# A change to a kernel

A Trainium2 kernel in Tile. Each change is traced through the code before it is run; then its result is given, and at the end why.

## The inputs

From the reference program:

~~~python
D_MODEL = 2048
BATCH = 1
SEQ = 256
DEPTH = 1
MEM_LEN = 256
MIX_W = D_MODEL
LRU_W = MIX_W // 4
LRU_BLOCKS = 4
LRU_CONV = 4
LRU_C = 8.0
ML_W = 3 * MIX_W // 8
ML_HEADS = 4
ML_DH = ML_W // ML_HEADS
ML_QKV_BLOCK = 4
ML_CONV = 4
ML_CHUNK = 128
MO_W = MIX_W - LRU_W - ML_W
MO_HEADS = 6
MO_DH = MO_W // MO_HEADS
MOBA_BLOCK = 256
MOBA_TOPK = 3
MOBA_Q_CHUNK = 16
XA_HEADS = 4
XA_DH = 128
XA_W = XA_HEADS * XA_DH
RMS_EPS = 1e-6
LN_EPS = 1e-5
NEG_INF = -1e30
SPLIT_SIZES = (LRU_W, LRU_W, ML_W, ML_W, ML_W, ML_HEADS, ML_HEADS, MO_W, MO_W, MO_W, MO_W)
IN_COLS = sum(SPLIT_SIZES)
SPLIT_POINTS = tuple(int(v) for v in np.cumsum(SPLIT_SIZES)[:-1])
kernel_name = "hybrid_lru_mlstm_moba_block"
~~~

The reference program's inputs, by name, type and shape:

~~~text
x: float32 [1, 256, 2048]
mem: float32 [1, 256, 2048]
mix_norm_g: float32 [1, 2048]
w_in: float32 [1, 2048, 6408]
lru_conv_w: float32 [1, 4, 512]
lru_conv_b: float32 [1, 512]
lru_wa: float32 [1, 4, 128, 128]
lru_ba: float32 [1, 512]
lru_wx: float32 [1, 4, 128, 128]
lru_bx: float32 [1, 512]
lru_lambda: float32 [1, 512]
ml_conv_w: float32 [1, 4, 768]
ml_conv_b: float32 [1, 768]
ml_wq: float32 [1, 192, 4, 4]
ml_wk: float32 [1, 192, 4, 4]
ml_wv: float32 [1, 192, 4, 4]
ml_bi: float32 [1, 4]
ml_bf: float32 [1, 4]
ml_norm_g: float32 [1, 768]
w_out: float32 [1, 2048, 2048]
xa_norm_g: float32 [1, 2048]
mem_norm_g: float32 [1, 2048]
xa_wq: float32 [1, 2048, 512]
xa_wkv: float32 [1, 2048, 1024]
xa_wo: float32 [1, 512, 2048]
final_norm_g: float32 [2048]
~~~

## The kernel

This version passes the check below.

~~~python
from collections import deque
from contextlib import ExitStack
import concourse.bass as bass
import concourse.tile as tile
from concourse import mybir
from concourse._compat import with_exitstack
from concourse.masks import make_identity
F32 = mybir.dt.float32
F32R = mybir.dt.float32r
AF = mybir.ActivationFunctionType
OP = mybir.AluOpType
AX = mybir.AxisListType
PSUM = bass.MemoryType.PSUM
T = 256
D = 2048
NK = D // 128
ML_DH = 192
RMS_EPS = 1e-6
LN_EPS = 1e-5
SLOPES = [0.25, 0.0625, 0.015625, 0.00390625, 0.5, 0.125]
DH_SCALE = 128 ** -0.5
ML_SCALE = ML_DH ** -0.5
O_LX, O_LZ, O_U, O_O, O_Z, O_IF, O_Q, O_K, O_V, O_MZ = (
    0, 512, 1024, 1792, 2560, 3328, 3336, 4104, 4872, 5640)
def _cols(*starts):
    return [(s, 128) for s in starts]
def _t(off, *tiles):
    return [off + 128 * i for i in tiles]
GROUPS = [
    ("lx", "w_in", "W", "x", _cols(*_t(O_LX, 0, 1, 2, 3))),
    ("u0", "w_in", "W", "x", _cols(*_t(O_U, 0, 1, 2, 3))),
    ("u1", "w_in", "W", "x", _cols(*_t(O_U, 4, 5), *_t(O_LZ, 0, 1))),
    ("o0", "w_in", "X", "x", [(O_O, 384), (O_IF, 8)]),
    ("o1", "w_in", "X", "x", [(O_O + 384, 384)]),
    ("q0", "w_in", "W", "x", _cols(*_t(O_LZ, 2, 3), *_t(O_Q, 0, 1))),
    ("q1", "w_in", "W", "x", _cols(*_t(O_Q, 2, 3, 4, 5))),
    ("k0", "w_in", "W", "x", _cols(*_t(O_K, 0, 1, 2, 3))),
    ("k1", "w_in", "W", "x", _cols(*_t(O_K, 4, 5), *_t(O_Z, 0, 1))),
    ("v0", "w_in", "X", "x", [(O_V, 384)]),
    ("v1", "w_in", "X", "x", [(O_V + 384, 384)]),
    ("z0", "w_in", "W", "x", _cols(*_t(O_Z, 2, 3, 4, 5))),
    ("z1", "w_in", "W", "x", _cols(*_t(O_MZ, 0, 1, 2, 3))),
    ("z2", "w_in", "W", "x", _cols(*_t(O_MZ, 4, 5))),
    ("out0", "w_out", "X", "y", [(0, 512)]),
    ("out1", "w_out", "X", "y", [(512, 512)]),
    ("out2", "w_out", "X", "y", [(1024, 512)]),
    ("out3", "w_out", "X", "y", [(1536, 512)]),
    ("ck", "xa_wkv", "W", "m", _cols(0, 128, 256, 384)),
    ("cq", "xa_wq", "X", "h", [(0, 512)]),
    ("cv", "xa_wkv", "X", "m", [(512, 512)]),
    ("wo0", "xa_wo", "X", "c", [(0, 512)]),
    ("wo1", "xa_wo", "X", "c", [(512, 512)]),
    ("wo2", "xa_wo", "X", "c", [(1024, 512)]),
    ("wo3", "xa_wo", "X", "c", [(1536, 512)]),
]
VEC = [("mix_g", 16), ("xa_g", 16), ("mem_g", 16), ("cw", 16), ("cb", 4), ("ba", 4), ("bx", 4),
       ("lam", 4), ("mcw", 24), ("mcb", 6), ("ng", 6), ("wq", 24), ("wk", 24), ("wv", 24), ("bif", 8)]
VO = {}
_n = 0
for _name, _w in VEC:
    VO[_name] = _n
    _n += _w
NV = _n
def _chunks():
    out, off = [], 0
    for g, (name, mat, kind, act, cols) in enumerate(GROUPS):
        n = sum(c for _, c in cols)
        nk = 4 if mat == "xa_wo" else NK
        for j in range(nk // 2):
            out.append((g, j, n, off))
            off += 2 * 128 * n
    return out, off
CHUNKS, WS_SIZE = _chunks()
@with_exitstack
def kernel_body(ctx: ExitStack, tc: tile.TileContext, xT, memT, x, mem, ws, vec_d, lw_d, fg_d, out):
    nc = tc.nc
    V, S, P, G = nc.vector, nc.scalar, nc.tensor, nc.gpsimd
    cst = ctx.enter_context(tc.tile_pool(name="cst", bufs=1))
    acts = ctx.enter_context(tc.tile_pool(name="acts", bufs=16))
    wraw = ctx.enter_context(tc.tile_pool(name="wraw", bufs=4))
    whl = ctx.enter_context(tc.tile_pool(name="whl", bufs=6))
    stage = ctx.enter_context(tc.tile_pool(name="stage", bufs=2))
    wk = ctx.enter_context(tc.tile_pool(name="wk", bufs=1))
    bdp = ctx.enter_context(tc.tile_pool(name="bdp", bufs=2))
    sm = ctx.enter_context(tc.tile_pool(name="sm", bufs=1))
    accp = ctx.enter_context(tc.tile_pool(name="accp", bufs=2, space=PSUM))
    psp = ctx.enter_context(tc.tile_pool(name="psp", bufs=4, space=PSUM))
    ctx.enter_context(tc.manual_schedule())
    RAW_BUFS, SPLIT_AHEAD = 4, 4
    nps = [0]
    def ps():
        nps[0] += 1
        return psp.tile([128, 512], F32, tag="ps", name=f"ps{nps[0]}")
    def big(tag, *shape):
        n = 1
        for s in shape:
            n *= s
        t = wk.tile([128, 1556], F32, tag=f"w{tag}", name=f"w{tag}")
        v = t[:, :n]
        if len(shape) == 2:
            v = v.rearrange("p (a b) -> p a b", a=shape[0])
        elif len(shape) == 3:
            v = v.rearrange("p (a b c) -> p a b c", a=shape[0], b=shape[1])
        return v
    def small(name, *shape):
        t = sm.tile([128, *shape], F32, name=name, tag=name)
        return t
    def tt(out, a, b, op):
        V.tensor_tensor(out, a, b, op)
    def stt(out, a, s, b, op0, op1):
        V.scalar_tensor_tensor(out, a, s, b, op0=op0, op1=op1)
    raw, hi_w, lo_w = {}, {}, {}
    vec = cst.tile([128, NV], F32, name="vec")
    def vc(name, i, n=1):
        return vec[:, VO[name] + i:VO[name] + i + n]
    def load(i):
        if i >= len(CHUNKS):
            return
        g, j, n, off = CHUNKS[i]
        r = wraw.tile([128, 1024], F32, tag="raw", name=f"raw{i}")
        raw[i] = r
        nc.sync.dma_start(r[:, :2 * n], bass.AP(tensor=ws.tensor, offset=ws.offset + off,
                                                ap=[[2 * n, 128], [1, 2 * n]]))
    def split(i):
        if i >= len(CHUNKS):
            return
        g, j, n, off = CHUNKS[i]
        r = raw.pop(i)
        h = whl.tile([128, 1024], F32R, tag="wh", name=f"wh{i}")
        l = whl.tile([128, 1024], F32R, tag="wl", name=f"wl{i}")
        if GROUPS[g][0] == "cq":
            for kk in range(2):
                sl = slice(kk * n, (kk + 1) * n)
                gk = vc("xa_g", 2 * j + kk)
                S.activation(h[:, sl], r[:, sl], AF.Copy, scale=gk)
                stt(l[:, sl], r[:, sl], gk, h[:, sl].bitcast(F32), OP.mult, OP.subtract)
        else:
            S.activation(h[:, :2 * n], r[:, :2 * n], AF.Copy)
            tt(l[:, :2 * n], r[:, :2 * n], h[:, :2 * n].bitcast(F32), OP.subtract)
        hi_w[i], lo_w[i] = h, l
    act_hi = {"x": [None] * 8, "y": [None] * 8, "m": [None] * 8, "h": [None] * 8, "c": [None] * 2}
    act_lo = {"x": [None] * 8, "y": [None] * 8, "m": [None] * 8, "h": [None] * 8, "c": [None] * 2}
    def act_pair(which, j):
        h = acts.tile([128, 512], F32R, tag="ah", name=f"ah_{which}{j}")
        l = acts.tile([128, 512], F32R, tag="al", name=f"al_{which}{j}")
        act_hi[which][j], act_lo[which][j] = h, l
        return h, l
    staged = {}
    def stage_load(which, src, j):
        if which == "x":
            if j % 3 == 0:
                staged["big"] = big(5 + j // 3, 3, 2, 256)
            t = staged["big"][:, j % 3]
        else:
            t = stage.tile([128, 2, 256], F32, tag="st", name=f"st_{which}{j}")
        staged[which, j] = t
        nc.sync.dma_start(t, src[:, 2 * j:2 * j + 2, :])
    def stage_split(which, gname, j):
        t = staged.pop((which, j))
        h, l = act_pair(which, j)
        for kk in range(2):
            sl = slice(kk * 256, kk * 256 + 256)
            gk = vc(gname, 2 * j + kk)
            S.activation(h[:, sl], t[:, kk, :], AF.Copy, scale=gk)
            stt(l[:, sl], t[:, kk, :], gk, h[:, sl].bitcast(F32), OP.mult, OP.subtract)
    def split_pair(which, j, src):
        h, l = act_pair(which, j)
        S.activation(h, src, AF.Copy)
        tt(l, src, h.bitcast(F32), OP.subtract)
    acc = {}
    def mm(i):
        g, j, n, off = CHUNKS[i]
        name, mat, kind, act, cols = GROUPS[g]
        h, l = hi_w.pop(i), lo_w.pop(i)
        if j == 0:
            acc[g] = accp.tile([128, 2, 512], F32, tag="acc", name=f"acc_{name}")
        a = acc[g]
        xh, xl = act_hi[act][j], act_lo[act][j]
        for kk in range(2):
            first = j == 0 and kk == 0
            last = j == 7 and kk == 1
            if kind == "W":
                mv_h, mv_l = xh[:, kk * 256:kk * 256 + 256], xl[:, kk * 256:kk * 256 + 256]
                for m in range(n // 128):
                    o = a[:, m // 2, (m % 2) * 256:(m % 2) * 256 + 256]
                    sl = slice(kk * n + m * 128, kk * n + m * 128 + 128)
                    P.matmul(o, h[:, sl], mv_h, start=first and m % 2 == 0, stop=False, skip_group_check=True)
                    P.matmul(o, h[:, sl], mv_l, start=False, stop=False, skip_group_check=True)
                    P.matmul(o, l[:, sl], mv_h, start=False, stop=last, skip_group_check=True)
            else:
                mh, ml = h[:, kk * n:kk * n + n], l[:, kk * n:kk * n + n]
                for t in range(2):
                    o = a[:, t, :n]
                    sl = slice(kk * 256 + t * 128, kk * 256 + t * 128 + 128)
                    P.matmul(o, xh[:, sl], mh, start=first, stop=False)
                    P.matmul(o, xh[:, sl], ml, start=False, stop=False)
                    P.matmul(o, xl[:, sl], mh, start=False, stop=last)
    for j in range(2):
        stage_load("x", xT, j)
        if j == 0:
            nc.sync.dma_start(vec, vec_d)
        load(j)
    stage_load("x", xT, 2)
    load(2)
    ident = cst.tile([128, 128], F32, name="ident")
    make_identity(nc, ident)
    ones = cst.tile([128, 256], F32, name="ones")
    V.memset(ones, 1.0)
    lw = big(9, 8, 128)
    def iota_dist(tile_ap, base):
        n = tile_ap.shape[-1]
        G.iota(tile_ap, pattern=[[-1, n]], base=base, channel_multiplier=1, allow_small_or_imprecise_dtypes=True)
        G.affine_select(tile_ap, tile_ap, pattern=[[-1, n]], compare_op=OP.is_ge, fill=1e32, base=base,
                        channel_multiplier=1)
    cmask = small("mask", 384)
    dmask = cst.tile([128, 32, 4], F32, name="dmask")
    bd = {}
    def expand(name):
        t = bdp.tile([128, 6, 128], F32, name=f"bd_{name}", tag="bd")
        bd[name] = t
        for c in range(6):
            G.tensor_tensor(t[:, c, :].rearrange("p (b o) -> p b o", o=4), dmask,
                            vc(name, 4 * c, 4)[:, None, :].to_broadcast([128, 32, 4]), OP.mult)
    def late_consts():
        G.memset(cmask, 0.0)
        for sl, n in ((slice(0, 256), 256), (slice(256, 384), 128)):
            G.affine_select(cmask[:, sl], cmask[:, sl], pattern=[[1, n]], compare_op=OP.is_ge, fill=-1e30, base=0,
                            channel_multiplier=-1)
        G.memset(dmask, 1.0)
        G.affine_select(dmask, dmask, pattern=[[-4, 32], [0, 4]], compare_op=OP.is_ge, fill=0.0, base=0,
                        channel_multiplier=1)
        G.affine_select(dmask, dmask, pattern=[[4, 32], [0, 4]], compare_op=OP.is_ge, fill=0.0, base=3,
                        channel_multiplier=-1)
        expand("wq")
        expand("wk")
    half = small("half", 8)
    V.memset(half, -0.5)
    def rstd_of(out_t, ssq, n, eps):
        V.tensor_scalar(out_t, ssq, 1.0 / n, eps, op0=OP.mult, op1=OP.add)
        w = out_t.shape[-1]
        G.tensor_tensor(out_t, out_t, half[:, :w], OP.pow)
    def log1p(out_t, e, name):
        n = e.shape[-1]
        s, q, s2 = small(name + "_s", n), small(name + "_q", n), small(name + "_s2", n)
        V.tensor_scalar(q, e, 2.0, None, op0=OP.add)
        V.reciprocal(q, q)
        tt(s, e, q, OP.mult)
        tt(s2, s, s, OP.mult)
        V.tensor_scalar(q, s2, 1.0 / 15.0, None, op0=OP.mult)
        for c in (13, 11, 9, 7, 5, 3):
            stt(q, q, 1.0 / c, s2, OP.add, OP.mult)
        stt(q, q, 1.0, s, OP.add, OP.mult)
        V.tensor_scalar(out_t, q, 2.0, None, op0=OP.mult)
    sp8, nsp8 = small("sp8", 4), small("nsp8", 4)
    def softplus_lam():
        lam = vc("lam", 0, 4)
        e, m = small("sp_e", 4), small("sp_m", 4)
        stt(e, lam, -1.0, lam, OP.mult, OP.max)
        S.activation(e, e, AF.Exp, scale=-1.0)
        log1p(sp8, e, "sp")
        V.tensor_scalar(m, lam, -1.0, 0.0, op0=OP.mult, op1=OP.max)
        tt(sp8, sp8, m, OP.add)
        V.tensor_scalar(sp8, sp8, 8.0, None, op0=OP.mult)
        V.tensor_scalar(nsp8, sp8, -1.0, None, op0=OP.mult)
    rstd = {}
    rrow = {}
    def stats(which, src, tags):
        ssq = small(f"ssq_{which}", 2, 2)
        tiles = []
        for t in range(2):
            for hf in range(2):
                p = big(tags[2 * t + hf], 1024)
                nc.sync.dma_start(p, src[t * 128:t * 128 + 128, hf * 1024:hf * 1024 + 1024])
                tiles.append((t, hf, p))
        if which == "m":
            yield
        for t, hf, p in tiles:
            S.activation(p, p, AF.Square, accum_out=ssq[:, t, hf:hf + 1])
            yield
        r = small(f"rstd_{which}", 2)
        rstd[which] = r
        tt(r, ssq[:, :, 0], ssq[:, :, 1], OP.add)
        rstd_of(r, r, D, RMS_EPS)
        yield
        d = small("yt", 512)[:, :256].rearrange("p (a b) -> p a b", a=2)
        for t in range(2):
            V.tensor_scalar(d[:, t, :], ident, r[:, t:t + 1], None, op0=OP.mult)
        yield
        p = ps()
        P.matmul(p[:, :256], ones[:, :128], d.rearrange("p a b -> p (a b)"), start=True, stop=True)
        rr = small("rrow", 256)
        rrow[which] = rr
        S.activation(rr, p[:, :256], AF.Copy)
    def rb(which):
        return rrow[which][:, None, :].to_broadcast([128, 2, 256])
    def bank(a, b):
        return a[:, b, :].rearrange("p (a b) -> p a b", a=2)
    L = {}
    def lru_evac(a):
        xp = big(1, 4, 259)
        L["xp"] = xp
        V.memset(xp[:, :, 0:3], 0.0)
        for b in range(2):
            tt(xp[:, 2 * b:2 * b + 2, 3:259], bank(a, b), rb("x"), OP.mult)
        yield
    def lru_core():
        xp = L["xp"]
        xc = big(2, 4, 256)
        for c in range(4):
            S.activation(xc[:, c, :], xp[:, c, 0:256], AF.Identity, scale=vc("cw", 4 * c), bias=vc("cb", c))
            for j in range(1, 4):
                stt(xc[:, c, :], xp[:, c, j:j + 256], vc("cw", 4 * c + j), xc[:, c, :], OP.mult, OP.add)
            yield
        r, ig = big(3, 4, 256), big(4, 4, 256)
        for c in range(4):
            p = ps()
            P.matmul(p[:, :256], lw[:, c, :], xc[:, c, :], start=True, stop=True)
            P.matmul(p[:, 256:], lw[:, 4 + c, :], xc[:, c, :], start=True, stop=True)
            S.activation(r[:, c, :], p[:, :256], AF.Sigmoid, bias=vc("ba", c))
            S.activation(ig[:, c, :], p[:, 256:], AF.Sigmoid, bias=vc("bx", c))
            yield
        aa, th = big(5, 4, 256), big(6, 4, 256)
        for c in range(4):
            S.activation(aa[:, c, :], r[:, c, :], AF.Exp, scale=nsp8[:, c:c + 1])
            S.activation(th[:, c, :], r[:, c, :], AF.Tanh, scale=sp8[:, c:c + 1])
            if c % 2:
                yield
        tt(r, aa, aa, OP.mult)
        yield
        stt(th, r, 1.0, th, OP.add, OP.mult)
        yield
        S.activation(th, th, AF.Sqrt)
        tt(ig, ig, xc, OP.mult)
        yield
        tt(ig, th, ig, OP.mult)
        yield
        for c in range(4):
            V.tensor_tensor_scan(r[:, c, :], aa[:, c, :], ig[:, c, :], 0.0, op0=OP.mult, op1=OP.add)
        L["h"] = r
        yield
    def silu_evac(dst, a, b):
        tt(dst, bank(a, b), rb("x"), OP.mult)
        S.activation(dst, dst, AF.Silu)
    def lru_z(a, b, c):
        if c == 0:
            L["sz"] = big(1, 4, 256)
        silu_evac(L["sz"][:, c:c + 2, :], a, b)
        yield
    def lru_y():
        for j in range(2):
            yt = small("yt", 512)
            tt(yt, L["h"][:, 2 * j:2 * j + 2, :].rearrange("p a b -> p (a b)"),
               L["sz"][:, 2 * j:2 * j + 2, :].rearrange("p a b -> p (a b)"), OP.mult)
            split_pair("y", j, yt)
            yield
    M = {}
    def u_evac(a, b, c):
        if c == 0:
            M["u"] = big(7, 6, 259)
            V.memset(M["u"][:, :, 0:3], 0.0)
        tt(M["u"][:, c:c + 2, 3:259], bank(a, b), rb("x"), OP.mult)
        yield
    def ml_conv():
        u, uc = M["u"], big(8, 6, 256)
        M["uc"] = uc
        for c in range(6):
            S.activation(uc[:, c, :], u[:, c, 0:256], AF.Identity, scale=vc("mcw", 4 * c), bias=vc("mcb", c))
            for j in range(1, 4):
                stt(uc[:, c, :], u[:, c, j:j + 256], vc("mcw", 4 * c + j), uc[:, c, :], OP.mult, OP.add)
            yield
        for c in range(0, 6, 2):
            S.activation(uc[:, c:c + 2, :], uc[:, c:c + 2, :], AF.Silu)
        yield
    def o_evac(a, part):
        if part == 0:
            M["o"] = big(9, 2, 768)
            M["if"] = small("if", 2, 8)
            for t in range(2):
                stt(M["if"][:, t, :], a[:, t, 384:392], rstd["x"][:, t:t + 1], vc("bif", 0, 8), OP.mult, OP.add)
        for t in range(2):
            S.activation(M["o"][:, t, part * 384:part * 384 + 384], a[:, t, :384], AF.Sigmoid,
                         scale=rstd["x"][:, t:t + 1])
        yield
    def ml_gates():
        iff = M["if"]
        lf, e = small("lf", 8), small("lf_e", 8)
        f = iff[:, :, 4:8]
        e3 = e.rearrange("p (a b) -> p a b", a=2)
        lf3 = lf.rearrange("p (a b) -> p a b", a=2)
        stt(e3, f, -1.0, f, OP.mult, OP.max)
        S.activation(e, e, AF.Exp, scale=-1.0)
        log1p(lf, e, "lf")
        stt(lf3, f, 0.0, lf3, OP.min, OP.subtract)
        w = big(6, 6, 256)[:4]
        sel = w[:, 4:6, :].rearrange("p a (b c) -> p (a b) c", b=2)
        M["sel"] = sel
        G.memset(sel, 1.0)
        for h in range(4):
            G.affine_select(sel[:, h, :], sel[:, h, :], pattern=[[0, 128]], compare_op=OP.is_equal, fill=0.0,
                            base=-h, channel_multiplier=1)
        yield
        p = ps()
        for t in range(2):
            P.transpose(p[:4, t * 128:t * 128 + 128], lf3[:, t, :], ident)
            P.transpose(p[:4, 256 + t * 128:256 + t * 128 + 128], iff[:, t, 0:4], ident)
        cb, av, cm, ncm = (w[:, i, :] for i in range(4))
        V.tensor_tensor_scan(cb, ones[:4, :], p[:4, 0:256], 0.0, op0=OP.mult, op1=OP.add)
        tt(av, p[:4, 256:512], cb, OP.subtract)
        V.tensor_tensor_scan(cm, ones[:4, :], av, 0.0, op0=OP.mult, op1=OP.max)
        V.tensor_scalar(ncm, cm, -1.0, None, op0=OP.mult)
        tt(cb, ncm, cb, OP.subtract)
        M["ncm"] = ncm
        yield
        p = ps()
        for t in range(2):
            P.transpose(p[:, t * 8:t * 8 + 4], av[:, t * 128:t * 128 + 128], ident[:4, :4])
            P.transpose(p[:, t * 8 + 4:t * 8 + 8], cb[:, t * 128:t * 128 + 128], ident[:4, :4])
        p3 = p[:, :16].rearrange("p (a b) -> p a b", a=2)
        acol, enb = small("acol", 2, 4), small("enb", 2, 4)
        V.tensor_copy(acol, p3[:, :, 0:4])
        S.activation(enb, p3[:, :, 4:8], AF.Exp)
        M["acol"], M["enb"] = acol, enb
        yield
    def ml_qkv():
        u, uc = M["u"], M["uc"]
        qT, kT, v = big(2, 6, 256), big(5, 6, 256), big(4, 2, 4, 193)
        M["q"], M["k"], M["v"] = qT, kT, v
        V.memset(v[:, :, :, 192:193], 1.0)
        for dst, w, sc in ((qT, "wq", 1.0), (kT, "wk", ML_SCALE)):
            for c in range(0, 6, 2):
                p = ps()
                for cc in range(2):
                    P.matmul(p[:, cc * 256:cc * 256 + 256], bd[w][:, c + cc, :], uc[:, c + cc, :], start=True, stop=True)
                S.activation(dst[:, c:c + 2, :], p.rearrange("p (a b) -> p a b", a=2), AF.Copy, scale=sc)
                yield
            if w == "wq":
                expand("wv")
        for t in range(2):
            for hp in range(2):
                p = ps()
                for c in range(3):
                    P.matmul(p[:, c * 128:c * 128 + 128], u[:, 3 * hp + c, 3 + t * 128:3 + t * 128 + 128],
                             bd["wv"][:, 3 * hp + c, :], start=True, stop=True)
                S.activation(v[:, t, 2 * hp:2 * hp + 2, 0:192], p[:, :384].rearrange("p (a b) -> p a b", a=2), AF.Copy)
            yield
    FULL = [0, 2, 3, 5]
    HALF = [(1, 0), (1, 64), (4, 0), (4, 64)]
    def ml_heads():
        qT, kT, v = M["q"], M["k"], M["v"]
        acol, ncm = M["acol"], M["ncm"]
        hh = big(3, 2, 768)
        M["h"] = hh
        E, Sp, PT, ND = {}, {}, {}, {}
        def scores(h):
            pn = ps()
            P.matmul(pn[:, :256], M["sel"][:, h, :], ncm, start=True, stop=True)
            e = small(f"mo_l{h % 2}", 384)
            E[h] = e
            stt(e[:, :256], pn[:, :256], acol[:, 0, h:h + 1], cmask[:, :256], OP.add, OP.add)
            stt(e[:, 256:], pn[:, 128:256], acol[:, 1, h:h + 1], cmask[:, 256:], OP.add, OP.add)
            S.activation(e, e, AF.Exp)
            p = ps()
            f, (hf, b) = FULL[h], HALF[h]
            for sl, s0, j0 in ((slice(0, 256), 0, 0), (slice(256, 384), 128, 128)):
                P.matmul(p[:, sl], kT[:, f, s0:s0 + 128], qT[:, f, j0:256], start=True, stop=False)
                P.matmul(p[:, sl], kT[b:b + 64, hf, s0:s0 + 128], qT[b:b + 64, hf, j0:256], start=False, stop=True)
            tt(e, p[:, :384], e, OP.mult)
        def values(h):
            e = E[h]
            for t in range(2):
                if h % 2 == 0:
                    ND[t] = ps()
                o = ND[t][:, (h % 2) * 193:(h % 2) * 193 + 193]
                P.matmul(o, e[:, t * 128:t * 128 + 128], v[:, 0, h, :], start=True, stop=t == 0)
                if t:
                    P.matmul(o, e[:, 256:384], v[:, 1, h, :], start=False, stop=True)
        def outputs(hp):
            for t in range(2):
                nd = ND[t][:, :386].rearrange("p (a b) -> p a b", a=2)
                rd = small("ml_rd", 2)
                tt(rd, nd[:, :, 192], M["enb"][:, t, 2 * hp:2 * hp + 2], OP.max)
                stt(rd, nd[:, :, 192], -1.0, rd, OP.mult, OP.max)
                V.reciprocal(rd, rd)
                for hh_ in range(2):
                    h = 2 * hp + hh_
                    sl = slice(h * 192, h * 192 + 192)
                    stt(hh[:, t, sl], nd[:, hh_, 0:192], rd[:, hh_:hh_ + 1], M["o"][:, t, sl], OP.mult, OP.mult)
        for n in range(6):
            if n < 4:
                scores(n)
            yield
            if 1 <= n <= 4:
                values(n - 1)
            yield
            if n in (2, 4):
                outputs(n // 2 - 1)
            yield
    def ml_norm():
        hh = M["h"]
        mv, rs = small("ml_mv", 8, 2), small("ml_rs", 8)
        for t in range(2):
            for h in range(4):
                st = small("ml_st", 6)
                V.bn_stats(st, hh[:, t, h * 192:h * 192 + 192])
                V.bn_aggr(mv[:, 4 * t + h, :], st)
            yield
        V.tensor_scalar(rs, mv[:, :, 1], LN_EPS, None, op0=OP.add)
        G.tensor_tensor(rs, rs, half[:, :8], OP.pow)
        yield
        for t in range(2):
            for h in range(4):
                sl = slice(h * 192, h * 192 + 192)
                i = 4 * t + h
                V.tensor_scalar(hh[:, t, sl], hh[:, t, sl], mv[:, i, 0:1], rs[:, i:i + 1], op0=OP.subtract, op1=OP.mult)
            yield
        hT = big(5, 6, 256)
        M["hT"] = hT
        for c in range(0, 6, 2):
            p = ps()
            for cc in range(2):
                for t in range(2):
                    P.transpose(p[:, cc * 256 + t * 128:cc * 256 + t * 128 + 128],
                                hh[:, t, (c + cc) * 128:(c + cc) * 128 + 128], ident)
            for cc in range(2):
                S.activation(hT[:, c + cc, :], p[:, cc * 256:cc * 256 + 256], AF.Copy, scale=vc("ng", c + cc))
            yield
    def ml_z(a, b, c):
        if c == 0:
            M["sz"] = big(6, 6, 256)
        silu_evac(M["sz"][:, c:c + 2, :], a, b)
        yield
    def gated_y(src, sz, base):
        for j in range(3):
            yt = small("yt", 512)
            tt(yt, src[:, 2 * j:2 * j + 2, :].rearrange("p a b -> p (a b)"),
               sz[:, 2 * j:2 * j + 2, :].rearrange("p a b -> p (a b)"), OP.mult)
            split_pair("y", base + j, yt)
            yield
    B = {}
    def qk_evac(which, tag, a, b, c):
        if c == 0:
            B[which] = big(tag, 6, 256)
        tt(B[which][:, c:c + 2, :], bank(a, b), rb("x"), OP.mult)
        yield
    def v_evac(a, part):
        if part == 0:
            B["v"] = big(9, 2, 768)
        for t in range(2):
            S.activation(B["v"][:, t, part * 384:part * 384 + 384], a[:, t, :384], AF.Copy, scale=rstd["x"][:, t:t + 1])
        yield
    def mo_heads():
        q, k, v = B["q"], B["k"], B["v"]
        dist = small("mask", 384)
        iota_dist(dist[:, :128], 0)
        iota_dist(dist[:, 128:], 128)
        oT = big(1, 6, 256)
        B["o"] = oT
        Lg, PT = {}, {}
        def scores(h):
            p = ps()
            P.matmul(p[:, 0:128], q[:, h, 0:128], k[:, h, 0:128], start=True, stop=True)
            P.matmul(p[:, 128:384], q[:, h, 128:256], k[:, h, :], start=True, stop=True)
            l = small(f"mo_l{h % 2}", 384)
            Lg[h] = l
            stt(l, dist, -SLOPES[h] / DH_SCALE, p[:, :384], OP.mult, OP.add)
            mx, sm_ = small(f"mo_mx{h % 3}", 2), small(f"mo_sm{h % 3}", 2)
            V.reduce_max(mx[:, 0:1], l[:, 0:128], axis=AX.X)
            V.reduce_max(mx[:, 1:2], l[:, 128:384], axis=AX.X)
            V.tensor_scalar(mx, mx, -DH_SCALE, None, op0=OP.mult)
            for t, sl in ((0, slice(0, 128)), (1, slice(128, 384))):
                S.activation(l[:, sl], l[:, sl], AF.Exp, scale=DH_SCALE, bias=mx[:, t:t + 1], accum_out=sm_[:, t:t + 1])
            V.reciprocal(sm_, sm_)
            for t, sl in ((0, slice(0, 128)), (1, slice(128, 384))):
                V.tensor_scalar(l[:, sl], l[:, sl], sm_[:, t:t + 1], None, op0=OP.mult)
        def transposes(h):
            l = Lg[h]
            p = ps()
            for i in range(3):
                P.transpose(p[:, i * 128:i * 128 + 128], l[:, i * 128:i * 128 + 128], ident)
            pt = small(f"mo_p{h % 2}", 384)
            PT[h] = pt
            S.activation(pt, p[:, :384], AF.Copy)
        def values(h):
            pt = PT[h]
            p = ps()
            vs = slice(h * 128, h * 128 + 128)
            P.matmul(p[:, 0:256], v[:, 0, vs], pt[:, 0:256], start=True, stop=False, skip_group_check=True)
            P.matmul(p[:, 128:256], v[:, 1, vs], pt[:, 256:384], start=False, stop=True, skip_group_check=True)
            V.tensor_copy(oT[:, h, :], p[:, 0:256])
        for n in range(8):
            if n < 6:
                scores(n)
            if n >= 2:
                values(n - 2)
            if 1 <= n <= 6:
                transposes(n - 1)
            yield
    def mo_z(a, b, c):
        if c == 0:
            B["sz"] = big(2, 6, 256)
        silu_evac(B["sz"][:, c:c + 2, :], a, b)
        yield
    def mo_y(j0, j1):
        for j in range(j0, j1):
            yt = small("yt", 512)
            tt(yt, B["o"][:, 2 * j:2 * j + 2, :].rearrange("p a b -> p (a b)"),
               B["sz"][:, 2 * j:2 * j + 2, :].rearrange("p a b -> p (a b)"), OP.mult)
            split_pair("y", 5 + j, yt)
            yield
    X1 = {}
    XT_TAGS = (3, 4, 7, 8)
    ssq1 = small("ssq1", 2, 4)
    def x1_load(g):
        X1[g] = big(XT_TAGS[g], 2, 512)
        nc.sync.dma_start(X1[g], bass.AP(tensor=x.tensor, offset=x.offset + g * 512,
                                         ap=[[D, 128], [128 * D, 2], [1, 512]]))
        return
        yield
    def x1_evac(a, g):
        t1 = X1[g]
        for t in range(2):
            tt(t1[:, t, :], a[:, t, :], t1[:, t, :], OP.add)
            junk = small("yt", 512)
            S.activation(junk, t1[:, t, :], AF.Square, accum_out=ssq1[:, t, g:g + 1])
        yield
        for j in range(2):
            p = ps()
            for kk in range(2):
                for t in range(2):
                    P.transpose(p[:, kk * 256 + t * 128:kk * 256 + t * 128 + 128],
                                t1[:, t, (2 * j + kk) * 128:(2 * j + kk) * 128 + 128], ident)
            split_pair("h", 2 * g + j, p)
            yield
    def x1_rstd():
        r = small("rstd_1", 2)
        rstd["1"] = r
        V.reduce_sum(r, ssq1, axis=AX.X)
        rstd_of(r, r, D, RMS_EPS)
        yield
    def mem_prep():
        for j in range(8):
            stage_load("m", memT, j)
            yield
            if j >= 1:
                stage_split("m", "mem_g", j - 1)
                yield
        stage_split("m", "mem_g", 7)
        yield
    C = {}
    def ck_evac(a):
        C["k"] = big(1, 4, 256)
        for b in range(2):
            tt(C["k"][:, 2 * b:2 * b + 2, :], bank(a, b), rb("m"), OP.mult)
        yield
    def cq_evac(a):
        q = big(2, 2, 512)
        for t in range(2):
            S.activation(q[:, t, :], a[:, t, :], AF.Copy, scale=rstd["1"][:, t:t + 1])
        yield
        qT = big(5, 2, 512)
        for t in range(2):
            p = ps()
            for h in range(4):
                P.transpose(p[:, h * 128:h * 128 + 128], q[:, t, h * 128:h * 128 + 128], ident)
            S.activation(qT[:, t, :], p, AF.Copy)
        yield
        pr = [big(6, 4, 256), big(9, 4, 256)]
        for t in range(2):
            mx, sm_ = small(f"ca_mx{t}", 4), small(f"ca_sm{t}", 4)
            for hp in range(2):
                p = ps()
                for hh_ in range(2):
                    h = 2 * hp + hh_
                    P.matmul(p[:, hh_ * 256:hh_ * 256 + 256], qT[:, t, h * 128:h * 128 + 128], C["k"][:, h, :],
                             start=True, stop=True)
                V.reduce_max(mx[:, 2 * hp:2 * hp + 2], p.rearrange("p (a b) -> p a b", a=2), axis=AX.X)
                V.tensor_scalar(mx[:, 2 * hp:2 * hp + 2], mx[:, 2 * hp:2 * hp + 2], -DH_SCALE, None, op0=OP.mult)
                for hh_ in range(2):
                    h = 2 * hp + hh_
                    S.activation(pr[t][:, h, :], p[:, hh_ * 256:hh_ * 256 + 256], AF.Exp, scale=DH_SCALE,
                                 bias=mx[:, h:h + 1], accum_out=sm_[:, h:h + 1])
            V.reciprocal(sm_, sm_)
            for h in range(4):
                V.tensor_scalar(pr[t][:, h, :], pr[t][:, h, :], sm_[:, h:h + 1], None, op0=OP.mult)
            yield
        C["pT"] = [big(2, 4, 2, 128), big(5, 4, 2, 128)]
        for t in range(2):
            for hp in range(2):
                p = ps()
                for i in range(4):
                    h, m = 2 * hp + i // 2, i % 2
                    P.transpose(p[:, i * 128:i * 128 + 128], pr[t][:, h, m * 128:m * 128 + 128], ident)
                S.activation(C["pT"][t][:, 2 * hp:2 * hp + 2, :, :].rearrange("p a b c -> p (a b c)"), p, AF.Copy)
            yield
    def cv_out(a):
        v = big(6, 2, 512)
        for t in range(2):
            S.activation(v[:, t, :], a[:, t, :], AF.Copy, scale=rstd["m"][:, t:t + 1])
        C["oh"], C["ol"] = [], []
        for t in range(2):
            p = ps()
            for h in range(4):
                for m in range(2):
                    P.matmul(p[:, h * 128:h * 128 + 128], v[:, m, h * 128:h * 128 + 128], C["pT"][t][:, h, m, :],
                             start=m == 0, stop=m == 1)
            oh, ol = act_pair("c", t)
            S.activation(oh, p, AF.Copy)
            tt(ol, p, oh.bitcast(F32), OP.subtract)
            C["oh"].append(oh)
            C["ol"].append(ol)
    ssq2 = small("ssq2", 2, 4)
    fgt = []
    def fg_load(tags):
        for i, tag in enumerate(tags):
            t = big(tag, 1024)
            fgt.append(t)
            nc.sync.dma_start(t, bass.AP(tensor=fg_d.tensor, offset=fg_d.offset + i * 1024, ap=[[0, 128], [1, 1024]]))
    def wo_unit(first, g, t):
        p = ps()
        for h in range(4):
            i = first + 2 * g + h // 2
            hw, lw_ = hi_w[i], lo_w[i]
            sl, n = slice(h * 128, h * 128 + 128), (h % 2) * 512
            P.matmul(p, C["oh"][t][:, sl], hw[:, n:n + 512], start=h == 0, stop=False)
            P.matmul(p, C["oh"][t][:, sl], lw_[:, n:n + 512], start=False, stop=False)
            P.matmul(p, C["ol"][t][:, sl], hw[:, n:n + 512], start=False, stop=h == 3)
        x1 = X1[g][:, t, :]
        tt(x1, p, x1, OP.add)
        junk = small("yt", 512)
        S.activation(junk, x1, AF.Square, accum_out=ssq2[:, t, g:g + 1])
    def final(t):
        r = small(f"rstd_2{t}", 1)
        V.reduce_sum(r, ssq2[:, t, :], axis=AX.X)
        rstd_of(r, r, D, RMS_EPS)
        for g in range(4):
            x1 = X1[g][:, t, :]
            gb = fgt[g // 2][:, (g % 2) * 512:(g % 2) * 512 + 512]
            if g % 2 == 0:
                S.activation(x1, x1, AF.Copy, scale=r)
                G.tensor_tensor(x1, x1, gb, OP.mult)
            else:
                stt(x1, x1, r, gb, OP.mult, OP.mult)
            nc.sync.dma_start(out[t * 128:t * 128 + 128, g * 512:g * 512 + 512], x1)
    queue = deque()
    def bg(*gens):
        queue.extend(gens)
    def urgent(*gens):
        for g in reversed(gens):
            queue.appendleft(g)
    def step():
        while queue:
            try:
                next(queue[0])
                return
            except StopIteration:
                queue.popleft()
    def drain():
        while queue:
            step()
    def call(f, *args):
        f(*args)
        yield
    def done(name, a):
        if name == "lx":
            urgent(lru_evac(a))
            bg(call(softplus_lam), lru_core())
        elif name == "u0":
            urgent(u_evac(a, 0, 0), u_evac(a, 1, 2))
        elif name == "u1":
            urgent(u_evac(a, 0, 4), lru_z(a, 1, 0))
            bg(ml_conv(), ml_qkv())
        elif name == "o0":
            urgent(o_evac(a, 0))
            bg(ml_gates())
        elif name == "o1":
            urgent(o_evac(a, 1))
        elif name == "q0":
            urgent(lru_z(a, 0, 2), qk_evac("q", 7, a, 1, 0))
            bg(lru_y(), ml_heads())
        elif name == "q1":
            urgent(qk_evac("q", 7, a, 0, 2), qk_evac("q", 7, a, 1, 4))
        elif name == "k0":
            urgent(qk_evac("k", 8, a, 0, 0), qk_evac("k", 8, a, 1, 2))
            bg(ml_norm())
        elif name == "k1":
            urgent(qk_evac("k", 8, a, 0, 4), ml_z(a, 1, 0))
        elif name == "v0":
            urgent(v_evac(a, 0))
        elif name == "v1":
            urgent(v_evac(a, 1))
            bg(mo_heads())
        elif name == "z0":
            urgent(ml_z(a, 0, 2), ml_z(a, 1, 4))
            bg(gated_y(M["hT"], M["sz"], 2))
        elif name == "z1":
            urgent(mo_z(a, 0, 0), mo_z(a, 1, 2))
            bg(mo_y(0, 2))
        elif name == "z2":
            urgent(mo_z(a, 0, 4))
            bg(mo_y(2, 3), x1_load(0), x1_load(1), stats("m", mem, (5, 6, 9, 1)), x1_load(2), x1_load(3), mem_prep())
        elif name.startswith("out"):
            g = int(name[3])
            urgent(x1_evac(a, g))
            if g == 3:
                bg(x1_rstd())
        elif name == "ck":
            urgent(ck_evac(a))
        elif name == "cq":
            urgent(cq_evac(a))
        elif name == "cv":
            C["acc"] = a
    first_wo = next(i for i, c in enumerate(CHUNKS) if GROUPS[c[0]][0] == "wo0")
    NS = first_wo
    bg(stats("x", x, (1, 2, 3, 4)))
    for j in range(2):
        stage_split("x", "mix_g", j)
        split(j)
    for j in range(3, 8):
        stage_load("x", xT, j)
        if j < 6:
            load(j)
    nc.sync.dma_start(lw, lw_d)
    late_consts()
    nl, nsx = 6, 2
    nsp = 2
    for i in range(NS):
        while nsx < 8 and nsx <= i + 2:
            stage_split("x", "mix_g", nsx)
            nsx += 1
        while nsp <= min(i + SPLIT_AHEAD, 2 * i + 2):
            split(nsp)
            nsp += 1
            while nl < nsp + RAW_BUFS:
                load(nl)
                nl += 1
        mm(i)
        g, j = CHUNKS[i][:2]
        if (j == 7):
            done(GROUPS[g][0], acc.pop(g))
        step()
        if i < 8:
            step()
    drain()
    cv_out(C["acc"])
    fg_load((1, 9))
    while nsp < first_wo + 6:
        split(nsp)
        nsp += 1
        load(nl)
        nl += 1
    wo_unit(first_wo, 0, 0)
    wo_unit(first_wo, 0, 1)
    while nsp < len(CHUNKS):
        split(nsp)
        nsp += 1
    for g in range(1, 4):
        wo_unit(first_wo, g, 0)
    final(0)
    for g in range(1, 4):
        wo_unit(first_wo, g, 1)
    final(1)
def kernel(**inputs):
    import numpy as np
    import concourse.bacc as bacc
    from concourse.bass_utils import run_bass_kernel_spmd
    a = {k: np.asarray(v) for k, v in inputs.items()}
    x, mem = a["x"][0], a["mem"][0]
    def tok_t(m):
        return np.ascontiguousarray(m.T.reshape(NK, 128, T).transpose(1, 0, 2))
    mats = {k: a[k][0] for k in ("w_in", "w_out", "xa_wq", "xa_wkv", "xa_wo")}
    parts = []
    for name, mat, kind, act, cols in GROUPS:
        w = np.concatenate([mats[mat][:, s:s + c] for s, c in cols], axis=1)
        n = w.shape[1]
        w = w.reshape(-1, 2, 128, n).transpose(0, 2, 1, 3)
        parts.append(w.reshape(-1))
    ws = np.concatenate(parts)
    def col(v):
        return v.reshape(-1, 128).T
    def taps(w):
        return w.T.reshape(-1, 128, 4).transpose(1, 0, 2).reshape(128, -1)
    def blocks(w):
        return w.reshape(6, 128, 4).transpose(1, 0, 2).reshape(128, 24)
    vec = np.concatenate([
        col(a["mix_norm_g"][0]), col(a["xa_norm_g"][0]), col(a["mem_norm_g"][0]),
        taps(a["lru_conv_w"][0]), col(a["lru_conv_b"][0]), col(a["lru_ba"][0]), col(a["lru_bx"][0]),
        col(a["lru_lambda"][0]), taps(a["ml_conv_w"][0]), col(a["ml_conv_b"][0]), col(a["ml_norm_g"][0]),
        blocks(a["ml_wq"][0]), blocks(a["ml_wk"][0]), blocks(a["ml_wv"][0]),
        np.tile(np.concatenate([a["ml_bi"][0], a["ml_bf"][0]])[None, :], (128, 1))], axis=1)
    lw = np.concatenate([a["lru_wa"][0], a["lru_wx"][0]], axis=0).transpose(1, 0, 2)
    arrays = {"xT": tok_t(x), "memT": tok_t(mem), "x": x, "mem": mem, "ws": ws, "vec": vec, "lw": lw,
              "fg": a["final_norm_g"]}
    arrays = {k: np.ascontiguousarray(v) for k, v in arrays.items()}
    nc = bacc.Bacc("TRN2", target_bir_lowering=False, num_devices=1)
    aps = [nc.dram_tensor(k, v.shape, F32, kind="ExternalInput").ap() for k, v in arrays.items()]
    out = nc.dram_tensor("out", (T, D), F32, kind="ExternalOutput").ap()
    with tile.TileContext(nc) as tc:
        kernel_body(tc, *aps, out)
    r = run_bass_kernel_spmd(nc, [arrays], core_ids=[0])
    return r.results[0]["out"].reshape(1, T, D)
~~~

## The check

Each version is built for the chip and then run in the instruction-level simulator with its race detector on. The run must end, and the outputs must be finite and agree with the reference within bounds. A version can fail by a data race, a semaphore race, a deadlock, NaN or inf, wrong values, a read of memory that it has not written, or a refusal by the build. The simulator fills memory that was never written with NaN and refuses most reads of bytes that still belong to an earlier tile. Tile gives a tile its slot at its first write; tiles of one tag take their slots in the order in which the code first writes them, while other ready work may be reordered; a deadlock over slots is found when the kernel is built. The race detector takes semaphore waits and drains, with what follows from them, as order. Queue order serves between TensorE's matmuls and transposes, except in the row-tile case below; on another engine it does not order a compute instruction's write after an earlier compute instruction's read, whatever the distance. It also counts as data races, when nothing orders them, two engines on one PSUM bank and 32-partition quadrant, reads included; two matmuls from different row tiles of one tiling mode into one bank and quadrant; and two Pool instructions in which different Q7 cores both read or both write the same 16 partitions, the cores being counted from each operand's start partition. A wait on an engine's compute instruction covers its earlier compute instructions. Most reads of SBUF or PSUM bytes last written under another tensor's name are refused, padding included.

## Change 1, to the kernel above

~~~diff
--- before.py
+++ after.py
@@ -119,6 +119,11 @@
         g, j, n, off = CHUNKS[i]
         r = wraw.tile([128, 1024], F32, tag="raw", name=f"raw{i}")
         raw[i] = r
+        if i < 2:
+            for kk in range(2):
+                nc.sync.dma_start(r[:, kk * n:kk * n + n], bass.AP(tensor=ws.tensor, offset=ws.offset + off + kk * n,
+                                                                  ap=[[2 * n, 128], [1, n]]))
+            return
         nc.sync.dma_start(r[:, :2 * n], bass.AP(tensor=ws.tensor, offset=ws.offset + off,
                                                 ap=[[2 * n, 128], [1, 2 * n]]))
     def split(i):
@@ -128,7 +133,12 @@
         r = raw.pop(i)
         h = whl.tile([128, 1024], F32R, tag="wh", name=f"wh{i}")
         l = whl.tile([128, 1024], F32R, tag="wl", name=f"wl{i}")
-        if GROUPS[g][0] == "cq":
+        if i < 2:
+            for kk in range(2):
+                sl = slice(kk * n, (kk + 1) * n)
+                S.activation(h[:, sl], r[:, sl], AF.Copy)
+                tt(l[:, sl], r[:, sl], h[:, sl].bitcast(F32), OP.subtract)
+        elif GROUPS[g][0] == "cq":
             for kk in range(2):
                 sl = slice(kk * n, (kk + 1) * n)
                 gk = vc("xa_g", 2 * j + kk)
@@ -163,6 +173,7 @@
             gk = vc(gname, 2 * j + kk)
             S.activation(h[:, sl], t[:, kk, :], AF.Copy, scale=gk)
             stt(l[:, sl], t[:, kk, :], gk, h[:, sl].bitcast(F32), OP.mult, OP.subtract)
+        return t
     def split_pair(which, j, src):
         h, l = act_pair(which, j)
         S.activation(h, src, AF.Copy)
@@ -195,13 +206,10 @@
                     P.matmul(o, xh[:, sl], mh, start=first, stop=False)
                     P.matmul(o, xh[:, sl], ml, start=False, stop=False)
                     P.matmul(o, xl[:, sl], mh, start=False, stop=last)
-    for j in range(2):
+    nc.scalar.dma_start(vec, vec_d)
+    for j in range(3):
         stage_load("x", xT, j)
-        if j == 0:
-            nc.sync.dma_start(vec, vec_d)
         load(j)
-    stage_load("x", xT, 2)
-    load(2)
     ident = cst.tile([128, 128], F32, name="ident")
     make_identity(nc, ident)
     ones = cst.tile([128, 256], F32, name="ones")
@@ -212,7 +220,6 @@
         G.iota(tile_ap, pattern=[[-1, n]], base=base, channel_multiplier=1, allow_small_or_imprecise_dtypes=True)
         G.affine_select(tile_ap, tile_ap, pattern=[[-1, n]], compare_op=OP.is_ge, fill=1e32, base=base,
                         channel_multiplier=1)
-    cmask = small("mask", 384)
     dmask = cst.tile([128, 32, 4], F32, name="dmask")
     bd = {}
     def expand(name):
@@ -222,10 +229,6 @@
             G.tensor_tensor(t[:, c, :].rearrange("p (b o) -> p b o", o=4), dmask,
                             vc(name, 4 * c, 4)[:, None, :].to_broadcast([128, 32, 4]), OP.mult)
     def late_consts():
-        G.memset(cmask, 0.0)
-        for sl, n in ((slice(0, 256), 256), (slice(256, 384), 128)):
-            G.affine_select(cmask[:, sl], cmask[:, sl], pattern=[[1, n]], compare_op=OP.is_ge, fill=-1e30, base=0,
-                            channel_multiplier=-1)
         G.memset(dmask, 1.0)
         G.affine_select(dmask, dmask, pattern=[[-4, 32], [0, 4]], compare_op=OP.is_ge, fill=0.0, base=0,
                         channel_multiplier=1)
@@ -264,24 +267,24 @@
         V.tensor_scalar(nsp8, sp8, -1.0, None, op0=OP.mult)
     rstd = {}
     rrow = {}
-    def stats(which, src, tags):
-        ssq = small(f"ssq_{which}", 2, 2)
-        tiles = []
-        for t in range(2):
-            for hf in range(2):
-                p = big(tags[2 * t + hf], 1024)
-                nc.sync.dma_start(p, src[t * 128:t * 128 + 128, hf * 1024:hf * 1024 + 1024])
-                tiles.append((t, hf, p))
-        if which == "m":
-            yield
-        for t, hf, p in tiles:
-            S.activation(p, p, AF.Square, accum_out=ssq[:, t, hf:hf + 1])
-            yield
+    sq = {}
+    def square(which, t, j):
+        if j == 0:
+            sq[which] = small("mask", 512)
+            S.activation(sq[which], t.rearrange("p a b -> p (a b)"), AF.Square)
+        else:
+            q = small("yt", 512)
+            S.activation(q, t.rearrange("p a b -> p (a b)"), AF.Square)
+            tt(sq[which], sq[which], q, OP.add)
+    def stats(which):
+        p = ps()
+        for t in range(2):
+            for kk in range(2):
+                P.matmul(p[:, t:t + 1], sq[which][:, kk * 256 + t * 128:kk * 256 + t * 128 + 128], ones[:, 0:1],
+                         start=kk == 0, stop=kk == 1)
         r = small(f"rstd_{which}", 2)
         rstd[which] = r
-        tt(r, ssq[:, :, 0], ssq[:, :, 1], OP.add)
-        rstd_of(r, r, D, RMS_EPS)
-        yield
+        rstd_of(r, p[:, 0:2], D, RMS_EPS)
         d = small("yt", 512)[:, :256].rearrange("p (a b) -> p a b", a=2)
         for t in range(2):
             V.tensor_scalar(d[:, t, :], ident, r[:, t:t + 1], None, op0=OP.mult)
@@ -371,6 +374,7 @@
         for c in range(0, 6, 2):
             S.activation(uc[:, c:c + 2, :], uc[:, c:c + 2, :], AF.Silu)
         yield
+        yield
     def o_evac(a, part):
         if part == 0:
             M["o"] = big(9, 2, 768)
@@ -391,6 +395,12 @@
         S.activation(e, e, AF.Exp, scale=-1.0)
         log1p(lf, e, "lf")
         stt(lf3, f, 0.0, lf3, OP.min, OP.subtract)
+        cmask = small("mask", 512)[:, :384]
+        M["mask"] = cmask
+        G.memset(cmask, 0.0)
+        for sl, n in ((slice(0, 256), 256), (slice(256, 384), 128)):
+            G.affine_select(cmask[:, sl], cmask[:, sl], pattern=[[1, n]], compare_op=OP.is_ge, fill=-1e30, base=0,
+                            channel_multiplier=-1)
         w = big(6, 6, 256)[:4]
         sel = w[:, 4:6, :].rearrange("p a (b c) -> p (a b) c", b=2)
         M["sel"] = sel
@@ -447,7 +457,7 @@
     HALF = [(1, 0), (1, 64), (4, 0), (4, 64)]
     def ml_heads():
         qT, kT, v = M["q"], M["k"], M["v"]
-        acol, ncm = M["acol"], M["ncm"]
+        acol, ncm, cmask = M["acol"], M["ncm"], M["mask"]
         hh = big(3, 2, 768)
         M["h"] = hh
         E, Sp, PT, ND = {}, {}, {}, {}
@@ -550,7 +560,7 @@
         yield
     def mo_heads():
         q, k, v = B["q"], B["k"], B["v"]
-        dist = small("mask", 384)
+        dist = small("mask", 512)[:, :384]
         iota_dist(dist[:, :128], 0)
         iota_dist(dist[:, 128:], 128)
         oT = big(1, 6, 256)
@@ -588,12 +598,12 @@
             P.matmul(p[:, 128:256], v[:, 1, vs], pt[:, 256:384], start=False, stop=True, skip_group_check=True)
             V.tensor_copy(oT[:, h, :], p[:, 0:256])
         for n in range(8):
-            if n < 6:
-                scores(n)
             if n >= 2:
                 values(n - 2)
             if 1 <= n <= 6:
                 transposes(n - 1)
+            if n < 6:
+                scores(n)
             yield
     def mo_z(a, b, c):
         if c == 0:
@@ -642,9 +652,9 @@
             stage_load("m", memT, j)
             yield
             if j >= 1:
-                stage_split("m", "mem_g", j - 1)
+                square("m", stage_split("m", "mem_g", j - 1), j - 1)
                 yield
-        stage_split("m", "mem_g", 7)
+        square("m", stage_split("m", "mem_g", 7), 7)
         yield
     C = {}
     def ck_evac(a):
@@ -726,21 +736,20 @@
             P.matmul(p, C["ol"][t][:, sl], hw[:, n:n + 512], start=False, stop=h == 3)
         x1 = X1[g][:, t, :]
         tt(x1, p, x1, OP.add)
-        junk = small("yt", 512)
-        S.activation(junk, x1, AF.Square, accum_out=ssq2[:, t, g:g + 1])
+        S.activation(p, x1, AF.Square, accum_out=ssq2[:, t, g:g + 1])
+        tt(x1, x1, fgt[g // 2][:, (g % 2) * 512:(g % 2) * 512 + 512], OP.mult)
     def final(t):
         r = small(f"rstd_2{t}", 1)
         V.reduce_sum(r, ssq2[:, t, :], axis=AX.X)
         rstd_of(r, r, D, RMS_EPS)
         for g in range(4):
             x1 = X1[g][:, t, :]
-            gb = fgt[g // 2][:, (g % 2) * 512:(g % 2) * 512 + 512]
-            if g % 2 == 0:
+            if g % 2:
                 S.activation(x1, x1, AF.Copy, scale=r)
-                G.tensor_tensor(x1, x1, gb, OP.mult)
+                nc.scalar.dma_start(out[t * 128:t * 128 + 128, g * 512:g * 512 + 512], x1)
             else:
-                stt(x1, x1, r, gb, OP.mult, OP.mult)
-            nc.sync.dma_start(out[t * 128:t * 128 + 128, g * 512:g * 512 + 512], x1)
+                V.tensor_scalar(x1, x1, r, None, op0=OP.mult)
+                nc.sync.dma_start(out[t * 128:t * 128 + 128, g * 512:g * 512 + 512], x1)
     queue = deque()
     def bg(*gens):
         queue.extend(gens)
@@ -797,7 +806,7 @@
             bg(mo_y(0, 2))
         elif name == "z2":
             urgent(mo_z(a, 0, 4))
-            bg(mo_y(2, 3), x1_load(0), x1_load(1), stats("m", mem, (5, 6, 9, 1)), x1_load(2), x1_load(3), mem_prep())
+            bg(mo_y(2, 3), x1_load(0), x1_load(1), x1_load(2), x1_load(3), mem_prep(), stats("m"))
         elif name.startswith("out"):
             g = int(name[3])
             urgent(x1_evac(a, g))
@@ -811,35 +820,39 @@
             C["acc"] = a
     first_wo = next(i for i, c in enumerate(CHUNKS) if GROUPS[c[0]][0] == "wo0")
     NS = first_wo
-    bg(stats("x", x, (1, 2, 3, 4)))
+    xt = {}
     for j in range(2):
-        stage_split("x", "mix_g", j)
+        xt[j] = stage_split("x", "mix_g", j)
         split(j)
     for j in range(3, 8):
         stage_load("x", xT, j)
         if j < 6:
             load(j)
-    nc.sync.dma_start(lw, lw_d)
-    late_consts()
-    nl, nsx = 6, 2
-    nsp = 2
+    nl, nsx, nsp, nsq = 6, 2, 2, 0
     for i in range(NS):
         while nsx < 8 and nsx <= i + 2:
-            stage_split("x", "mix_g", nsx)
+            xt[nsx] = stage_split("x", "mix_g", nsx)
             nsx += 1
-        while nsp <= min(i + SPLIT_AHEAD, 2 * i + 2):
+        while nsp <= min(i + SPLIT_AHEAD, max(i + 2, 2 * i - 2)):
             split(nsp)
             nsp += 1
             while nl < nsp + RAW_BUFS:
                 load(nl)
                 nl += 1
         mm(i)
+        if i == 0:
+            late_consts()
+        if i == 3:
+            nc.sync.dma_start(lw, lw_d)
+        while nsq < nsx and nsq < 2 * i - 2:
+            square("x", xt[nsq], nsq)
+            nsq += 1
+            if nsq == 8:
+                bg(stats("x"))
         g, j = CHUNKS[i][:2]
-        if (j == 7):
+        if j == 7:
             done(GROUPS[g][0], acc.pop(g))
         step()
-        if i < 8:
-            step()
     drain()
     cv_out(C["acc"])
     fg_load((1, 9))
~~~

### Trace

1. Hunks in order.
- `load`/`split`: chunks 0 and 1 are loaded and split in two halves of n columns (tags raw, wh, wl).
- `stage_split` returns the staged tile `t`.
- `vec` loads from the ACT queue; the first three x loads are merged into one loop.
- `cmask` leaves `late_consts` and is built in `ml_gates` as `small("mask", 512)[:, :384]`.
- `square` and the new `stats`: sums of squares in `sq` (tag mask, scratch tag yt), reduced by N=1 matmuls into a `ps()` tile; the loads into w1..w4 go.
- `ml_conv` gains a yield; `mo_heads` reorders its stages; `dist` uses the 512-wide mask tag.
- `mem_prep` calls `square`; `stats("m")` is queued last.
- `wo_unit`: Square writes PSUM `p`, gain multiplied there; `final` rescales, with stores on two queues.
- Main loop: new split limit, `late_consts` at i=0, `lw` load at i=3, squares, one `step()` per trip.

2. Half loads: n=512, offset `off + kk * n`, row step 2n, so columns 0..511 and 512..1023 of each row are both written, and both halves are split.

3. Split limit: i=0 gives min(4,2)=2, i=3 gives 5, i=5 gives 8, i=6 gives 10, then i+4. Chunk i is always split before `mm(i)`, with at most 5 live in the 6 whl slots. Loads 4 and 5 wait for raw slots freed by splits 0 and 1, which need only earlier loads.

4. Squares: i=2 does 0,1; i=3 does 2,3; i=4 does 4,5; i=5 has nsx=8 and does 6,7, then queues `stats("x")`. The steps at i=5 and i=6 run its two segments, so `rrow["x"]` exists before `lru_evac` at i=7. Staged tiles sit in w5, w6, w7, next allocated at i≥15. `stage_split` leaves `t` unscaled. `sq[p, kk*256+tok]` summed over j, partitions and kk gives the sum over all 2048 features.

5. `stats` matmuls: the `start` at t=1 clears the bank's written-bits after column 0 is finished, and data stays. `rstd_of` reads PSUM on VectorE only; the Pool pow works on SBUF `r`. The Trainium skill does not forbid an fp32 matmul with N=1.

6. The queue, one `next` per trip. A generator with k yields takes k steps, and its tail runs in the step that starts the next one.
- 7 `lru_evac`, 8 `softplus_lam`, 9-12 conv, 13-14 gates c0,c1.
- 15,16 `u_evac`; 17,18 gates c2,c3; 19,20 exp/tanh; 21, 22 two `lru_core` segments.
- 23 `u_evac(a,0,4)`, 24 `lru_z` c=0; 25, 26, 27 finish `lru_core` (`L["h"]` set at 27).
- 28-30 `ml_conv` c0-2; 31 `o_evac` 0; 32-34 c3-5; 35 Silu; 36 extra yield.
- 37,38 wq; 39 `o_evac` 1; 40 wq c4; 41 `expand("wv")` plus wk c0; 42, 43 wk; 44, 45 v; 46 `ml_gates` segment 1.
- 47, 48 q0 evacuations (`big(7)` after the last read of `u` at 45); 49, 50 gates; 51, 52 `lru_y`; 53, 54 `ml_heads` segments 1-2.

7. Is a single-slot tile replaced while still needed? `lw` (w9) is loaded at i=3 and last read at 18; `M["o"]` takes w9 at 31. `w` takes w6 at 46, after `th` ends at 26. qT/kT/v take w2/w5/w4 at 37, after step 27. `hh` takes w3 at 53, after `lru_y` at 52. Each follows its predecessor's last read.

8. `ml_heads` has 18 segments: 55, 56 are urgent, 57-62 run segments 3-8, 63, 64 are k0 evacuations, 65-70 run segments 9-14. Segments n=0..5 are 1-3, 4-6, 7-9, 10-12, 13-15, 16-18. `scores(3)` is segment 10 at i=66, the last read of `sel`, `ncm` (w6) and `cmask`. `ml_z` takes w6 at 72, later. Segment 15, `outputs(1)`, lands at 73 after the urgent steps 71, 72; it is the last read of `M["o"]`. 74-76 are empty segments, 77, 78 `ml_norm` statistics, and `v_evac` takes w9 at 79, after 73.

9. PSUM ring of 4: ND0, ND1 at segment 5, then pn and p at segment 7, last read at segment 9 (i=65); no `ps()` occurs in the urgent steps. Segment 10 allocates only after that, so no slot cycle forms.

10. `ml_norm` has 8 yields: 77, 78, 80 (rs), 81, 82, then `hT = big(5…)` at 83, 84, 85. `M["hT"]` is read by `done("z0")` at i=95, so it exists. 87 `v_evac` 1; `mo_heads` runs 88-94 (n=0..6), 95, 96 `ml_z`, 97 n=7, 98-100 `gated_y`. `oT` takes w1 at 88, after 52. `mo_z` takes w2 at 103; 105, 106 `mo_y`.

11. `mo_heads` order: at trip n, `values(n-2)` reads `mo_p{n%2}`, written at trip n-1; `transposes(n-1)` reads the other `mo_l`; `scores(n)` reallocates `mo_l{n%2}`, last read at trip n-1. n=0 scores only; n=7 `values(5)` only. Consistent.

12. The z2 group ends at i=111: 111 `mo_z`, 112 `mo_y(2,3)` sets y pair 7, needed by `mm(119)`. At 113 the four `x1_load` generators return without yielding, and `mem_prep` loads j=0. X1 takes w3, w4, w7, w8, all dead since step 97. `mem_prep` has 16 yields: 113-118 (6), 119-121 `x1_evac`, 122-126 (11), 127-129, 130-134 (16). 135-137 `x1_evac` 2; 138, 139 `stats("m")`. `ck_evac` follows 151 and reads `rrow["m"]`, set at 139.

13. Stage pool, 2 slots: load j+1 is traced after split and square of j-1, so its slot is released. The yt scratch is allocated and used within a segment. Acts pool, 16 slots: y 8 and m 8 would fill it before h pairs. x pairs die at `mm(111)`. At 120, 121 h0, h1; at 128, 129 h2, h3; m reaches 8 at 134. Live count at 134: 8 y + 8 m + 4 h = 20, above 16, with y read until `mm(143)`.

14. The passing code has the same peak need of y, m and h before 143, so the count is rechecked against the pool: `acts` has `bufs=16` per tag. Old timing put `stats("m")` (7 steps) before `mem_prep`. Old: 113-118 stats, 122 rest plus load 0, 123-126 give m0, m1 (yields: L0, L1, S0, L2, S1), 130-134 give L3, S2, L4, S3, L5, so m0-3 and h0-3 make 16 at 134; h4 at 136 makes 17. An allocation beyond 16 therefore occurs there too. It waits on y0, released at `mm(136)`, traced just before step 136; h5 at 137 takes y1's slot after `mm(137)`, and so on to 143. The old code fits exactly.

15. New count: after 118 (L0, L1, S0, L2, S1, L3) m0, m1 make 10; h0, h1 make 12; 122-126 (S2, L4, S3, L5, S4) make 15; h2 at 128 makes 16; h3 at step 129 is the 17th. No slot frees until `mm(136)` reads y0. Under `manual_schedule` the ACT write of h3 stands before `split(134)` (traced at i=130), which `mm(134)` needs, and PE runs `mm(134)` before `mm(136)`. That is a cycle over slots. Even with reordering, h3's PSUM tile stays held, and m5-7, h4, h5 also queue; the builder's freedom under `manual_schedule` is not printed, and deferral could dissolve the cycle.

16. Tail: Square writes fp32 PSUM after `tt` reads `p`, ordered by Tile; `ssq2` is taken before the gain, and r times gain commutes. `fg_load` precedes `wo_unit`.

17. The other hunks close. The expected first failure is the slot cycle on tags ah/al at step 129, found at build.

Verdict before the run: it deadlocks (chance of passing: 14 in 100).

### Result

The version deadlocked.

~~~text
DeadlockException: Deadlock detected!
Tile ah_h3_4209 (needed by I-4211, InstActivation from kernel.py::179) is waiting for a slot of tag 'ah' of pool 'acts' (bufs=16); all of that tag's slots are held by ah_h0_3982, ah_h1_4009, ah_h2_4182, ah_m0_3859, ah_m1_3905, ah_m2_4031, ah_m3_4078, ah_m4_4125, ah_y0_1877, ah_y1_1913, ah_y2_3438, ah_y3_3474, ah_y4_3510, ah_y5_3648, ah_y6_3672, ah_y7_3789.
Tile raw138_4217 (needed by I-4218, InstDMACopy from kernel.py::127) is waiting for a slot of tag 'raw' of pool 'wraw' (bufs=4); all of that tag's slots are held by raw134_4111, raw135_4138, raw136_4162, raw137_4190.
If the tiles on a line above must be live at the same time, raise bufs= for their tag or give some of them another tag.
  line 910, in kernel: with tile.TileContext(nc) as tc:
~~~

## Trying a fix

Step 15 found this fault. The first message line confirms it: ah_h3 is the 17th pair, the 16 holders being h0-h2, m0-m4 and y0-y7, with bufs=16. The repair must give back the seven waiting steps that the old stats("m") supplied; another acts buffer overfills SBUF.

~~~diff
--- before.py
+++ after.py
@@ -649,4 +649,6 @@
         yield
     def mem_prep():
+        for _ in range(7):
+            yield
         for j in range(8):
             stage_load("m", memT, j)
~~~

The first memory load moves to step 123, so at 134 there are 8 y, 4 m and 4 h pairs, exactly 16; h4 follows mm(136), which frees y0. m7 exists at 147, before mm(151), and stats("m") finishes at 149, before ck_evac. The count has no slack before 136. The main risk is a race that the build failure hid; the wider mask leaves SBUF nearly full. Chance of passing: 87 in 100.

The patched version passed the check.

The build and the check pass, so the slot cycle is gone and the rest of the change holds in this combination; the patched version was not run on a chip. The patch cures the fault. It gives up the early start of the memory loads, which fall back to trip 123. Seven is the number of waiting steps in the passing code; no smaller number was tried, so that the repair must give back all seven is not shown. That another `acts` buffer overfills SBUF was not tested.

## Why change 1 failed

A tile waits while all slots of its tag are held (message), and a slot frees only after its holder's last access. In the original kernel the seven steps of `stats("m", …)` ahead of `mem_prep()` protected these lines: only m0 existed at trip 129, the sixteenth tile came at 134, and the next followed the matmuls that free y0.

On a chip. The build stops while the instructions are being ordered, so no program exists and nothing reaches a chip.

The trace in hindsight. Step 15 decided it; its counts hold.

Step 14 has two false statements. "The same peak need" is wrong: at 134 the old code holds 16 tiles and the new one needs 20. "122 rest plus load 0, 123-126 give m0, m1" is one step early: 122 runs the seventh segment of `stats`, load 0 comes at 123, m0 at 125 and m1 at 130, and 130-134 are S1, L3, S2, L4, S3. Its total of 16 at 134 holds.

Step 13 is wrong that the yt scratch is allocated and used within a segment: `stats` writes `d` in that tag before its `yield` and the matmul reads it in the next segment. No other yt tile is taken between those two segments, so this does no harm here.

Step 15 left open whether the unprinted `manual_schedule` could defer h3; the build did not dissolve the cycle. Step 5 rested on the absence of a rule; the patched version keeps those N=1 matmuls and passes.

To carry over. When a change adds, removes or reorders generators or their yields in a queue that advances one step per trip, recount the live tiles of each shared tag trip by trip against `bufs`. Where the count passes `bufs`, check that the read that frees a slot does not depend on work traced after the waiting write on the same engine.
